# A change to a kernel

A Trainium2 kernel in raw Bass. Each change is traced through the code before it is run; then its result is given, and at the end why.

## The inputs

From the reference program:

~~~python
D_MODEL = 1024
BATCH = 1
SEQ = 1024
DEPTH = 1
N_META = 16
SSM_WIDTH = 1024
SSM_GROUP = 16
SSM_GROUPS = SSM_WIDTH // SSM_GROUP
SSM_STATE = 64
DT_MIN = 1e-3
DT_MAX = 1e-1
HGRN_WIDTH = 1024
HGRN_HEAD_DIM = 128
HGRN_HEADS = HGRN_WIDTH // HGRN_HEAD_DIM
HGRN_CHUNK = 16
D_FF = 2816
CONV_WIDTH = 3
EPS = 1e-6
IN_COLS = SSM_WIDTH + 4 * HGRN_WIDTH + 2 * D_MODEL
DEPTH_2 = 2
GRID_W = 64
CTX_LEN = 256
POOL_WINDOWS = (2, 4, 8, 16)
POOL_GROUPS = len(POOL_WINDOWS)
POOL_GROUP_DIM = D_MODEL // 8
POOL_WIDTH = POOL_GROUPS * POOL_GROUP_DIM
SGU_HEADS = 4
SGU_HEAD_DIM = D_MODEL // 8
SGU_WIDTH = SGU_HEADS * SGU_HEAD_DIM
CHUNK = 128
AB_IN = 2 * POOL_WIDTH + 3 * SGU_WIDTH
AB_MIX = POOL_WIDTH + SGU_WIDTH
FNET_HEADS = 4
FNET_HEAD_DIM = D_MODEL // 8
FNET_WIDTH = FNET_HEADS * FNET_HEAD_DIM
MLA_HEADS = 8
QK_NOPE = 64
QK_ROPE = 32
V_DIM = 64
Q_LORA = D_MODEL // 4
KV_LORA = D_MODEL // 8
MLA_WIDTH = MLA_HEADS * V_DIM
CD_MIX = FNET_WIDTH + MLA_WIDTH
Q_BLOCK = 128
def setup_inputs(seed=0):
    out = dict(first_inputs(seed))
    for name, value in second_inputs(seed + 1).items():
        if name != "x":
            out[name + "_2"] = value
    return out
def setup_inputs(seed=0):
    import zlib
    import numpy as np
    out = dict(_drawn_inputs(seed))
    spreads = {}
    factors = {'mix_norm_g': 3.55,
     'ssm_lambda_re': 64.0,
     'ssm_lambda_im': 3.138,
     'ssm_log_dt': 3.21,
     'ssm_b_re': 4.493,
     'ssm_b_im': 4.443,
     'ssm_c_re': 4.468,
     'ssm_c_im': 4.458,
     'hgrn_norm_g': 8.0,
     'ffn_norm_g': 4.077,
     'conv_b': 7.816,
     'final_norm_g': 2.891,
     'ctx_2': 8.0,
     'c_ctx_2': 8.0,
     'ab_b_mod_2': 8.0,
     'ab_pool_scale_2': 8.0,
     'ab_sgu_b_2': 8.0,
     'ab_ln_b_2': 5.548,
     'cd_b_mod_2': 8.0,
     'cd_q_norm_2': 8.0,
     'cd_kv_norm_2': 8.0,
     'cd_w_q_up_2': 8.0,
     'cd_w_kv_up_2': 4.381,
     'cd_ln_b_2': 5.703,
     'cd_fnet_w_2': 2.93}
    for name, (base, spread) in spreads.items():
        noise = np.random.default_rng([zlib.crc32(name.encode()), seed]).standard_normal(out[name].shape)
        drawn = base * np.exp(spread * noise) if base else spread * noise
        out[name] = __import__('jax').numpy.asarray(drawn.astype(out[name].dtype))
    for name, factor in factors.items():
        out[name] = (out[name] * factor).astype(out[name].dtype)
    return out
~~~

## The kernel

This version passes the check below. Parts that the changes do not touch are left out, as marked.

~~~python
from contextlib import ExitStack, contextmanager
import numpy as np
import concourse.bass as bass
from concourse import mybir
F32 = mybir.dt.float32
F32R = mybir.dt.float32r
ACT = mybir.ActivationFunctionType
ALU = mybir.AluOpType
AX = mybir.AxisListType
P = 128
D = 1024
# ... lines 12 to 17 stand in the diff
NCH = T1 // TAU
NPAIR = G // 2
HH = 8
CH = 32
NC = T1 // CH
# ... lines 23 to 28 left out
NH, NOPE, ROPE, VD = 8, 64, 32, 64
QL, KVL = 256, 128
class Halves:
    def __init__(self, first, second):
        self.parts, self.half = (first, second), first.shape[1]
    def __getitem__(self, key):
# ... lines 35 to 49 stand in the diff
    def __enter__(self):
        return self
    def sb(self, name, shape, dt=F32):
        return self.ctx.enter_context(self.nc.sbuf_tensor(f"{self.name}_{name}", list(shape), dt))
    def ps(self, name, shape, dt=F32):
        return self.ctx.enter_context(self.nc.psum_tensor(f"{self.name}_{name}", list(shape), dt))
    def sem(self, name):
        s = self.nc.alloc_semaphore(f"{self.name}_{name}")
        self.sems.append(s)
        return s
# ... lines 60 to 64 left out
class Chain:
    def __init__(self, eng, sem, n=0):
        self.eng, self.sem, self.n = eng, sem, n
    def inc(self, ins):
        ins.then_inc(self.sem, 1)
        self.n = self.n + 1
        return self.n
    def do(self, ins):
        self.eng.wait_ge(self.sem, self.inc(ins))
    @contextmanager
    def loop(self, trips, per):
        base = self.n
        with self.eng.Fori(0, trips) as i:
# ... lines 78 to 95 stand in the diff
        places = stage or [ph.sb(f"wstage{j}", (P, kt * P)) for j in range(2)]
        stage = [s[:, 0:kt * P] for s in places]
        early = 16 if warm else 0
# ... lines 99 to 106 stand in the diff
        high_ready, low_ready = ph.sem("high_ready"), ph.sem("low_ready")
        psum_full, psum_free = ph.sem("psum_full"), ph.sem("psum_free")
        out_ready = ph.sem("out_ready")
        act_step, dve_step = ph.sem("act_step"), ph.sem("dve_step")
# ... lines 111 to 117 stand in the diff
        half = mt // 2
        ns = len(sides)
        with nc.Block() as block:
            @block.sync
            def _(sp):
                def load(m, j, i):
# ... lines 124 to 134 stand in the diff
                    load_sides(j, j)
                if half > 1:
                    with sp.Fori(0, half - 1) as i:
                        for j in range(2):
                            sp.wait_ge(low_ready, 2 * i + j + 1)
                            load(2 * i + j + 2, j, i)
                        for j in range(2 if ns or store is not None else 0):
# ... lines 142 to 144 left out
                if following is not None:
                    for j in range(2):
                        sp.wait_ge(low_ready, mt - 1 + j)
                        k = following.shape[-1]
                        sp.dma_start(places[j][:, 0:k], following[j]).then_inc(w_landed[j], 16)
                for j in range(2):
                    put(mt - 2 + j, j)
                if following is not None:
                    for j in range(2):
                        sp.wait_ge(w_landed[j], 16 * (half + 1) - early)
                if store is not None:
                    for j in range(2):
                        sp.wait_ge(out_stored[j], 16 * half)
            @block.tensor
            def _(pe):
                with pe.Fori(0, half) as i:
# ... lines 161 to 167 stand in the diff
                def high(m, j, i):
                    if not (warm and isinstance(i, int) and i == 0):
                        act.wait_ge(w_landed[j], 16 * (i + 1) - early)
                    act.activation(wh[j][:, :], stage[j], ACT.Copy).then_inc(high_ready, 1)
                def one(m, j, i):
                    act.wait_ge(psum_full, m + 1)
# ... lines 174 to 176 left out
                if half > 1:
                    with ch.loop(half - 1, int(2 * steps[0])) as i:
# ... lines 179 to 184 left out
            def _(dve):
                ch = Chain(dve, dve_step)
                def low(m, j, i):
                    dve.wait_ge(high_ready, m + 1)
                    dve.tensor_tensor(wl[j][:, :], stage[j], wh[j][:, :].bitcast(F32),
                                      ALU.subtract).then_inc(low_ready, 1)
                def one(m, j, i):
                    dve.wait_ge(psum_full, m + 1)
                    if store is not None and i is not None:
# ... lines 194 to 199 stand in the diff
                    dve.wait_ge(psum_full, j + 1)
                    dve_epi(dve, j, j, 0, ch)
                    if half > 1:
                        low(j + 2, j, 1)
                if half > 2:
                    base = ch.n
                    with dve.Fori(1, half - 1) as i:
                        ch.n = base + (i - 1) * int(2 * steps[1])
# ... lines 208 to 210 left out
                    ch.n = base + (half - 2) * int(2 * steps[1])
                if half > 1:
                    for j in range(2):
                        one(mt - 2 + j, j, half - 1)
            if extra is not None:
                extra(block, e)
# ... lines 217 to 223 stand in the diff
        with nc.Block() as block:
# ... lines 225 to 237 stand in the diff
    act.activation(out, out, ACT.Exp, scale=-0.5).then_inc(sem, 1)
def prepare_input(nc, c, x_in, x, acc):
    with Phase(nc, "pre") as ph:
        t = [ph.sb(f"t{j}", (P, T1)) for j in range(2)]
        s = [ph.sb(f"s{j}", (P, T1)) for j in range(2)]
        v = ph.sb("v", (P, T1))
        landed = [ph.sem(f"landed{j}") for j in range(2)]
        squared, used, step = ph.sem("squared"), ph.sem("used"), ph.sem("step")
        with nc.Block() as block:
            @block.sync
            def _(sp):
                for m in range(DT):
                    if m >= 2:
                        sp.wait_ge(used, m - 1)
                    sp.dma_start(t[m % 2][:, :], x_in[m]).then_inc(landed[m % 2], 16)
            @block.scalar
            def _(act):
                for m in range(DT):
                    act.wait_ge(landed[m % 2], 16 * (m // 2 + 1))
                    if m >= 2:
                        act.wait_ge(used, m - 1)
                    act.activation(s[m % 2][:, :], t[m % 2][:, :], ACT.Square).then_inc(squared, 1)
            @block.vector
            def _(dve):
                ch = Chain(dve, step)
                for m in range(DT):
                    dve.wait_ge(landed[m % 2], 16 * (m // 2 + 1))
                    ch.do(dve.tensor_scalar(v[:, :], t[m % 2][:, :], c["mix_g"][:, m:m + 1], None, ALU.mult))
                    ch.do(split(dve, ch, x[0][:, m, :], x[1][:, m, :], v[:, :]))
                    dve.wait_ge(squared, m + 1)
                    if m == 0:
                        ins = dve.tensor_copy(acc[:, :], s[0][:, :])
                    else:
                        ins = dve.tensor_tensor(acc[:, :], acc[:, :], s[m % 2][:, :], ALU.add)
                    ins.then_inc(used, 1)
                    dve.wait_ge(used, m + 1)
def epi_scale_store(scale):
    def epi(e):
# ... lines 276 to 286 stand in the diff
        return act, dve
    return epi, (0, 1)
def epi_gate(add):
    def epi(e):
        gate = [e.ph.sb(f"gate{j}", (P, e.n)) for j in range(2)]
        gate_ready = e.ph.sem("gate_ready")
        def act(eng, m, j, i, ch):
            eng.wait_ge(e.side_landed[0][j], 16 * (i + 1))
# ... lines 295 to 309 stand in the diff
def epi_glu(x):
    def epi(e):
        gate = [e.ph.sb(f"gate{j}", (P, e.n)) for j in range(2)]
        gate_ready = e.ph.sem("gate_ready")
        def act(eng, m, j, i, ch):
            eng.activation(sview(gate[j][:, :], e.n), pview(e.ps[j], e.n), ACT.Sigmoid).then_inc(gate_ready, 1)
        def dve(eng, m, j, i, ch):
            eng.wait_ge(gate_ready, m + 1)
# ... lines 318 to 324 stand in the diff
def epi_residual_norm(x, g, acc):
    def epi(e):
        sq = [e.ph.sb(f"sq{j}", (P, e.n)) for j in range(2)]
        v = e.ph.sb("v", (P, e.n))
# ... lines 329 to 349 stand in the diff
class Order:
    def __init__(self, *names):
        self.names = names
    def at(self, i, name):
        return i * len(self.names) + self.names.index(name) + 1
def hgrn(nc, c, t, pin, x, mod):
    MT = 6 * DT
    MS, MB = MT // HH, 4
# ... lines 358 to 362 left out
    AB = Order("k_rows", "silu", "square", "raw", "log_square", "root")
    PF = Order("v_turned", "scores")
    PB = Order("k_turned", "out", "norm")
    with Phase(nc, "hgrn") as ph:
# ... lines 367 to 372 left out
        raw, square, root = w("raw"), w("square"), w("root")
        gx, warm = w("gx", NC), w("warm", 1)
        cond, mb, mw = ph.sb("cond", (P, DT, 2)), w("mod_bias", MT), [w(f"mod_w{j}", DT * P) for j in range(MB)]
        vt = ph.sb("vt", (P, 9, P))
        kt = ph.sb("kt", (P, 8, 4, P))
# ... lines 378 to 385 left out
        landed = {n: ph.sem(f"{n}_landed") for n in "qfvo"}
# ... lines 387 to 389 left out
        kv_full, kv_used, zeroed = ph.sem("kv_full"), ph.sem("kv_used"), ph.sem("zeroed")
        cond_in, cond_ready, mod_step = ph.sem("cond_in"), ph.sem("cond_ready"), ph.sem("mod_step")
        mod_in, mod_used = [ph.sem(f"mod_w_in{j}") for j in range(MB)], ph.sem("mod_w_used")
        def steps(eng, step):
# ... lines 394 to 398 left out
        with nc.Block() as block:
            @block.sync
            def _(sp):
                def load(n, buf, sec, h):
                    sp.dma_start(buf[:, :], pin[h + sec * DT]).then_inc(landed[n], 16)
# ... lines 404 to 425 left out
                sp.dma_start(mb[:, :], t["b_mod"]).then_inc(cond_in, 16)
# ... lines 427 to 442 left out
            def _(act):
                def gate(h):
                    act.wait_ge(landed["f"], 16 * (h + 1))
# ... lines 446 to 449 left out
                def exponentials(h, j):
                    act.wait_ge(vf, VF.at(h, "g_b"))
                    act.activation(e1[:, :], fp[:, :], ACT.Exp).then_inc(af, 1)
                    act.activation(e2[:, :], fp[:, :], ACT.Exp, scale=-1.0).then_inc(af, 1)
# ... lines 454 to 458 left out
                def k_rows(h):
                    act.wait_ge(pb, PB.at(h, "k_turned"))
                    for u in range(2):
                        r = CH * u
                        ins = act.activation(kt[r:r + CH, :, u, :],
                                             flat[r:r + CH, 0:1024].rearrange("p (b x) -> p b x", x=P), ACT.Copy)
                    ins.then_inc(ab, 1)
                def step(h, j, last):
# ... lines 467 to 471 left out
                    act.wait_ge(landed["o"], 16 * (h + 1))
# ... lines 473 to 476 left out
                    act.activation(square[:, :], po[:, 0:T1], ACT.Square).then_inc(ab, 1)
                    act.activation(raw[:, :], po[:, 0:T1], ACT.Copy).then_inc(ab, 1)
# ... lines 479 to 493 left out
            def _(pe):
                def turn_v(h):
                    pe.wait_ge(landed["v"], 16 * (h + 1))
# ... lines 497 to 516 left out
                def step(h, j, last):
# ... lines 518 to 548 left out
                    pe.wait_ge(ab, AB.at(h, "raw"))
# ... lines 550 to 638 left out
        landed = [ph.sem(f"landed{j}") for j in range(2)]
# ... lines 640 to 672 left out
def s5(nc, c, t, pin, up, yc):
    NP, NQ = NPAIR, 8
    with Phase(nc, "s5") as outer:
# ... lines 676 to 682 left out
        with Phase(nc, "s5w") as ph:
# ... lines 684 to 700 left out
            landed, step, sc = ph.sem("landed"), ph.sem("vector_step"), ph.sem("scalar_step")
            zeroed, w_ready, ker_ready = ph.sem("zeroed"), ph.sem("w_ready"), ph.sem("kernel_ready")
# ... lines 703 to 709 left out
            with nc.Block() as block:
# ... lines 711 to 762 left out
                def _(dve):
# ... lines 764 to 846 left out
                    dve.memset(toep[:, :, :, :], 0.0).then_inc(zeroed, 1)
                    dve.wait_ge(zeroed, 3)
                    dve.sem_inc(zeroed, 1)
                    for n in range(8):
# ... lines 851 to 855 left out
                        ins.then_inc(made_even, 1)
# ... lines 857 to 887 left out
        with Phase(nc, "s5m") as ph:
# ... lines 889 to 895 left out
            step, zeroed = ph.sem("vector_step"), ph.sem("zeroed")
# ... lines 897 to 902 left out
            with nc.Block() as block:
                @block.sync
                def _(sp):
                    for n in range(rounds):
                        for par in range(2):
                            sp.wait_ge(gelu, NT * (2 * n + par + 1))
# ... lines 909 to 968 left out
                def _(dve):
                    ch = Chain(dve, step)
                    tt = dve.tensor_tensor
                    def turns(n):
# ... lines 973 to 981 left out
                        while k < NCH - 1:
                            m = min(k, NCH - 1 - k)
                            s = slice(1, m + 1)
                            d = slice(k + 1, k + 1 + m)
# ... lines 986 to 992 left out
                            ch.do(tt(wi[:, :, d], u, v, ALU.add))
                            k *= 2
                    def turned_back(n):
                        for trip, (a, b) in enumerate(trips):
                            f = NT * n + trip
# ... lines 998 to 1000 left out
                            s = slice(a, b)
# ... lines 1002 to 1009 left out
                            ch.do(tt(er[:, s, :], t1[:, s, :], t2[:, s, :], ALU.add))
                    def states_of(n):
                        wr, wi = w_re[n % 2], w_im[n % 2]
                        for e in (er, ei):
                            flat = e[:, :, :].rearrange("p a c -> p (a c)")
                            ch.do(dve.tensor_tensor_scan(flat, dec[:, :, :].rearrange("p a c -> p (a c)"), flat, 0.0,
                                                         ALU.mult, ALU.add))
                        w = slice(0, NCH - 1)
                        ch.inc(tt(t1[:, :, w], er[:, :, w], wr[:, :, w], ALU.mult))
                        ch.do(tt(t2[:, :, w], ei[:, :, w], wi[:, :, w], ALU.mult))
                        if n:
                            dve.wait_ge(y_full, 2 * NT * n)
# ... lines 1022 to 1024 left out
                        ch.do(tt(si[:, :, 1:], t1[:, :, w], t2[:, :, w], ALU.add))
                        dve.sem_inc(states, 1)
                    dve.memset(sr[:, :, 0:1], 0.0).then_inc(zeroed, 1)
                    dve.memset(si[:, :, 0:1], 0.0).then_inc(zeroed, 1)
                    dve.wait_ge(zeroed, 2)
                    for n in range(rounds):
                        turns(n)
                        turned_back(n)
# ... lines 1033 to 1063 stand in the diff
def epi_residual():
    def epi(e):
        def act(eng, m, j, i, ch):
# ... lines 1067 to 1073 stand in the diff
        return act, dve
    return epi, (0, 1)
def epi_gated_residual(mod, n):
    def epi(e):
        scaled = [e.ph.sb(f"scaled{j}", (P, n)) for j in range(2)]
        scaled_ready = e.ph.sem("scaled_ready")
        def act(eng, m, j, i, ch):
            eng.wait_ge(e.side_landed[0][j], 16 * (i + 1))
            eng.activation(scaled[j][:, :], e.side[0][j][:, :], ACT.Copy, scale=ALPHA).then_inc(scaled_ready, 1)
        def dve(eng, m, j, i, ch):
            eng.wait_ge(scaled_ready, m + 1)
            for s, (a, b) in enumerate(((0, SEQ), (SEQ, n))[:1 if n == SEQ else 2]):
                ins = eng.scalar_tensor_tensor(out=e.out[j][:, a:b], in0=e.ps[j][:, a:b],
                                               scalar=mod[:, bass.ds(m + 2 * DT, 1), s],
                                               in1=scaled[j][:, a:b], op0=ALU.mult, op1=ALU.add)
                ch.do(ins)
# ... lines 1090 to 1092 left out
    return epi, (0, 1 if n == SEQ else 2)
def modulate(act, sem, done, mod, m, x, v, h, n):
    for s, (a, b) in enumerate(((0, SEQ), (SEQ, n))):
        act.activation(h[:, a:b], v[:, a:b], ACT.Identity, bias=mod[:, m, s:s + 1],
                       scale=mod[:, DT + m, s:s + 1]).then_inc(sem, 1)
    act.wait_ge(sem, done + 2)
    act.activation(x[0][:, m, :], h[:, :], ACT.Copy).then_inc(sem, 1)
def finish_first(nc, c, hd, ctx, x1, rms, mod, x):
    with Phase(nc, "finish") as ph:
        NB = 4
# ... lines 1103 to 1105 left out
        landed = [ph.sem(f"landed{j}") for j in range(NB)]
        stored = [ph.sem(f"stored{j}") for j in range(NB)]
        normed, modulated, low = ph.sem("normed"), ph.sem("modulated"), ph.sem("low")
        with nc.Block() as block:
            @block.sync
            def _(sp):
                def load(m):
                    j = m % NB
                    sp.dma_start(a[j][:, :], hd[m]).then_inc(landed[j], 16)
                    sp.dma_start(v[j][:, SEQ:], ctx[m]).then_inc(landed[j], 16)
                for m in range(NB):
                    load(m)
                for m in range(DT):
                    sp.wait_ge(normed, m + 1)
                    sp.dma_start(x1[m], v[m % NB][:, :]).then_inc(stored[m % NB], 16)
                    if m + NB < DT:
# ... lines 1122 to 1127 left out
            def _(dve):
                for m in range(DT + 1):
# ... lines 1130 to 1137 left out
                    dve.wait_ge(landed[j], 32 * (m // NB + 1))
                    dve.scalar_tensor_tensor(out=v[j][:, 0:SEQ], in0=a[j][:, META:META + SEQ],
                                             scalar=c["final_g"][:, m:m + 1], in1=rms[:, META:META + SEQ],
                                             op0=ALU.mult, op1=ALU.mult).then_inc(normed, 1)
            @block.scalar
            def _(act):
                for m in range(DT):
                    act.wait_ge(normed, m + 1)
                    act.wait_ge(landed[m % NB], 32 * (m // NB + 1))
# ... lines 1147 to 1149 left out
def layer_norm(nc, name, c, vd, n, g, b, out, mod=None, x=None):
    with Phase(nc, name) as ph:
# ... lines 1152 to 1154 left out
        sq = [ph.sb(f"sq{j}", (P, n)) for j in range(2)]
        ps = ph.ps("mean_sum", (P, 1536))
        pq = ph.ps("square_sum", (P, 1536))
        landed = [ph.sem(f"landed{m}") for m in range(DT)]
        summed, centred, squared, sq_used, rooted = (ph.sem(s) for s in ("summed", "centred", "squared", "sq_used",
                                                                         "rooted"))
        step, done, stored = ph.sem("step"), ph.sem("done"), ph.sem("stored")
        with nc.Block() as block:
            @block.sync
            def _(sp):
                for m in range(DT):
                    sp.dma_start(v[:, m, :], vd[m]).then_inc(landed[m], 16)
# ... lines 1167 to 1171 left out
            def _(pe):
                for m in range(DT):
                    pe.wait_ge(landed[m], 16)
# ... lines 1175 to 1178 left out
                for m in range(DT):
                    pe.wait_ge(squared, m + 1)
# ... lines 1181 to 1185 left out
            def _(act):
                act.wait_ge(summed, 1)
                act.activation(mean[:, :], ps[:, 0:n], ACT.Copy, scale=1.0 / D).then_inc(summed, 1)
                for m in range(DT):
# ... lines 1190 to 1192 left out
                    act.activation(sq[m % 2][:, :], v[:, m, :], ACT.Square).then_inc(squared, 1)
# ... lines 1194 to 1201 left out
            def _(dve):
                ch = Chain(dve, step)
                dve.wait_ge(summed, 2)
                for m in range(DT):
                    dve.wait_ge(landed[m], 16)
                    dve.tensor_tensor(v[:, m, :], v[:, m, :], mean[:, :], ALU.subtract).then_inc(centred, 1)
                dve.wait_ge(rooted, 2)
                dve.wait_ge(centred, DT)
                for m in range(DT + 1):
                    if m < DT:
                        ch.do(dve.scalar_tensor_tensor(out=v[:, m, :], in0=v[:, m, :], scalar=g[:, m:m + 1],
                                                       in1=root[:, :], op0=ALU.mult, op1=ALU.mult))
                        dve.tensor_scalar(v[:, m, :], v[:, m, :], b[:, m:m + 1], None, ALU.add).then_inc(done, 1)
# ... lines 1215 to 1219 left out
def pool_and_gate(nc, c, t, z, x):
    NCK = T2 // P
    PAD, W = 8, 8 + SEQ + 16 + CTX + 8
    with Phase(nc, "mixer") as ph:
        a, ga, inv = ph.sb("a", (P, T2)), ph.sb("ga", (P, T2)), ph.sb("inv", (P, T2))
        pad = ph.sb("pad", (P, W))
        s = [ph.sb(f"s{k}", (P, W)) for k in range(4)]
        d, sga = ph.sb("d", (P, T2)), ph.sb("silu_a", (P, T2))
        pw, scale = ph.sb("pool_w", (P, 4, P)), ph.sb("pool_scale", (P, 4))
# ... lines 1229 to 1233 left out
        ps = ph.ps("pooled", (P, 1536))
# ... lines 1235 to 1239 left out
        step, zeroed, rooted = ph.sem("step"), ph.sem("zeroed"), ph.sem("rooted")
# ... lines 1241 to 1244 left out
        with nc.Block() as block:
# ... lines 1246 to 1267 left out
            def _(act):
                for g in range(4):
                    act.wait_ge(stats, g + 1)
                    act.activation(root[:, :], mv[:, :, 1], ACT.Sqrt, bias=c["eps"][:, 0:1]).then_inc(rooted, 1)
# ... lines 1272 to 1302 left out
            def _(dve):
                ch = Chain(dve, step)
                tt = dve.tensor_tensor
                for b in [pad] + s:
                    dve.memset(b[:, :], 0.0).then_inc(zeroed, 1)
                dve.wait_ge(zeroed, 5)
                dve.wait_ge(small, 64)
                for g in range(4):
# ... lines 1311 to 1332 left out
                    dve.wait_ge(rooted, g + 1)
# ... lines 1334 to 1370 left out
        landed, g_landed = ([ph.sem(f"{n}{j}") for j in range(2)] for n in ("f_in_landed", "gate_landed"))
        first, first_out, second, second_out = (ph.sem(n) for n in ("first", "first_out", "second", "second_out"))
# ... lines 1373 to 1462 left out
def mla_operands(nc, c, t, z, zk, qc, kc, vc, room):
    QT = QL // P
# ... lines 1465 to 1471 left out
        sq = [ph.sb(f"sq{k}", (P, SEQ)) for k in range(QT)] + [ph.sb("sq_kv", (P, T2))]
# ... lines 1473 to 1476 left out
        landed, squared, summed, rooted, normed = (ph.sem(n) for n in ("landed", "squared", "summed", "rooted",
                                                                       "normed"))
# ... lines 1479 to 1566 left out
def attention(nc, c, z, qc, kc, vc, x, room):
# ... lines 1568 to 1571 left out
    scale = float(KD) ** -0.5
    with Phase(nc, "attn") as ph:
# ... lines 1574 to 1583 left out
        zeroed, scored, maxed, rows_made, rows_out = (ph.sem(n) for n in (
# ... lines 1585 to 1587 left out
        step, landed, back, back_used, silu = (ph.sem(n) for n in ("step", "landed", "back", "back_used", "silu"))
        with nc.Block() as block:
            @block.sync
            def _(sp):
                for m in range(4):
                    sp.dma_start(dg[:, m, :], z[10 + m]).then_inc(landed, 16)
            @block.tensor
            def _(pe):
# ... lines 1596 to 1635 left out
                pe.wait_ge(zeroed, 2)
# ... lines 1637 to 1664 left out
            def _(act):
                def rows(h):
                    act.wait_ge(rows_made, h + 1)
                    act.activation(qc[KD:KD + 1, h, :], pa[KD:KD + 1, 0:SEQ], ACT.Copy,
                                   scale=-1.0).then_inc(rows_out, 1)
                act.wait_ge(landed, 64)
# ... lines 1671 to 1673 left out
                for h in range(NH):
                    for k in range(NKT):
                        if h + 1 < NH and k == NQT:
                            rows(h + 1)
                        for b in range(2):
# ... lines 1679 to 1682 left out
                            act.activation(pt[u % PROB_RING][:, :], pb[u % SCORE_RING][:, :], ACT.Exp,
                                           scale=scale).then_inc(exped, 1)
            @block.vector
            def _(dve):
# ... lines 1687 to 1691 left out
                def normalise(h):
                    for b in range(2):
# ... lines 1694 to 1696 left out
                        ins = dve.tensor_tensor(o[:, HQ * b:HQ * (b + 1), VD * h:VD * (h + 1)], sums[:, :, 0:VD],
                                                rr[:, :].unsqueeze(2).broadcast_to([P, HQ, VD]), ALU.mult)
                        ins.then_inc(normal, 1)
# ... lines 1700 to 1706 left out
                dve.memset(mx[:, 0:KD], 0.0).then_inc(zeroed, 1)
                dve.memset(zero[:, :], 0.0).then_inc(zeroed, 1)
# ... lines 1709 to 1720 left out
def setup(nc, ph, t, c):
# ... lines 1722 to 1728 left out
    with Phase(nc, "setup") as s:
        m, e0, e1 = (s.sb(n, (P, HH)) for n in ("m", "e0", "e1"))
        landed, step, ex = s.sem("landed"), s.sem("step"), s.sem("exponentials")
        with nc.Block() as block:
            @block.sync
            def _(sp):
                for n, sh in shapes.items():
                    sp.dma_start(c[n][:], t[n]).then_inc(landed, 16)
                sp.wait_ge(landed, 16 * len(shapes))
            @block.vector
            def _(dve):
                ch = Chain(dve, step)
                dve.memset(c["ones"][:, :], 1.0)
                dve.memset(c["eps"][:, :], EPS)
                dve.wait_ge(landed, 16 * len(shapes))
# ... lines 1744 to 1748 left out
                ch.do(dve.tensor_tensor(e1[:, :], e0[:, :], e1[:, :], ALU.add))
                ch.do(dve.reciprocal(e1[:, :], e1[:, :]))
                ch.do(dve.tensor_tensor(c["lb"][:, :], e0[:, :], e1[:, :], ALU.mult))
                ch.do(dve.tensor_scalar(c["one_minus_lb"][:, :], c["lb"][:, :], -1.0, 1.0, ALU.mult, ALU.add))
# ... lines 1753 to 1757 left out
def build(nc, t):
    def scratch(name, tiles, n):
        return nc.dram_tensor(name, (tiles, P, n), F32, kind="Internal").ap()
    t["p"] = scratch("p", 7 * DT, T1)
    t["y_glu"] = scratch("y_glu", DT, T1)
    t["mb"] = scratch("mb", DT, T1)
# ... lines 1764 to 1767 left out
    own = lambda s, a, m: a[m]
# ... lines 1769 to 1772 left out
    with Phase(nc, "mix") as outer:
        rms = outer.sb("inverse_rms", (P, T1))
        acc = outer.sb("squares", (P, T1))
        xa = pair(outer, "z", DT, T1)
# ... lines 1777 to 1789 stand in the diff
        t["y_chunks"] = scratch("y_chunks", DT, T1)
        s5(nc, c, t, t["p"], t["u_chunks"], t["y_chunks"])
        with Phase(nc, "first") as outer:
            xa, xb = pair(outer, "operand_a", DT, T1), pair(outer, "operand_b", DT, T1)
# ... lines 1794 to 1816 stand in the diff
        t["x1"], t["x2"] = scratch("x1", DT, T2), scratch("x2", DT, T2)
        t["v"], t["abz"] = scratch("v", DT, T2), scratch("abz", 20, T2)
        t["v_out"] = scratch("v_out", DT, SEQ)
# ... lines 1820 to 1826 stand in the diff
    with Phase(nc, "abm") as inner:
        xb = pair(inner, "operand", DT, T2)
        pool_and_gate(nc, c, t, t["abz"], xb)
        epi, steps = epi_gated_residual(mod, T2)
        dense(nc, "ab_out", t["ab_w_out"], DT, DT, xb, T2, epi, sides=(t["x1"],), side_at=own,
              store=lambda m: t["v"][m], steps=steps)
    with Phase(nc, "cdx") as inner:
        xa = pair(inner, "operand", DT, T2)
        stage = [inner.sb(f"weights{j}", (P, DT * P)) for j in range(2)]
        layer_norm(nc, "ab_norm", c, t["v"], T2, c["ab_g"], c["ab_b"], t["x2"], mod2, xa)
        epi, steps = epi_scale_store(None)
        dense(nc, "cd_in", t["cd_w_in"], 14, DT, xa, SEQ, epi, store=lambda m: t["cdz"][m], steps=steps,
              stage=stage, following=t["cd_w_kv"])
        epi, steps = epi_scale_store(None)
        dense(nc, "cd_kv", t["cd_w_kv"], 2, DT, xa, T2, epi, store=lambda m: t["cdk"][m], steps=steps,
              stage=stage, warm=True)
    with Phase(nc, "cdm") as inner:
# ... lines 1844 to 1850 left out
        with Phase(nc, "cdo") as o:
            xf = pair(o, "spectrum", 4, SEQ)
            fourier(nc, c, t, t["cdz"], xf)
            epi, steps = epi_gated_residual(mod2, SEQ)
            dense(nc, "cd_out", t["cd_w_out"], DT, DT, [Halves(xf[j], xv[j]) for j in range(2)], SEQ, epi,
                  sides=(t["x2"],), side_at=lambda s, a, m: a[m][:, 0:SEQ], store=lambda m: t["v_out"][m],
                  steps=steps)
# ... lines 1858 to 1863 left out
def layout(a):
    f = np.float32
    o = {}
    xt = np.zeros((DT, P, T1), f)
    xt[:, :, :META] = a["meta_tokens"].T.reshape(DT, P, META)
    xt[:, :, META:META + SEQ] = a["x"][0].T.reshape(DT, P, SEQ)
    o["xt"] = xt
# ... lines 1871 to 1874 left out
    for n, k in (("w_in", "w_in"), ("w_hgrn_proj", "w_hgrn_proj"), ("w_glu", "ssm_w_glu"),
# ... lines 1876 to 1889 left out
    o["w_up"] = np.ascontiguousarray(weight_tiles(a["w_up"][0])[order])
# ... lines 1891 to 1893 left out
        o[f"w_down{n}"] = weight_tiles(a["w_down"][0][r0:r1])
# ... lines 1895 to 1957 left out
~~~

## The check

Each version is built for the chip and then run in the instruction-level simulator with its race detector on. The run must end, and the outputs must be finite and agree with the reference within bounds. A version can fail by a data race, a semaphore race, a deadlock, NaN or inf, wrong values, a read of memory that it has not written, or a refusal by the build. The simulator fills memory that was never written with NaN and refuses most reads of bytes that still belong to an earlier tile.

## Change 1, to the kernel above

~~~diff
--- before.py
+++ after.py
@@ -12,6 +12,7 @@
 DT = D // P
 SEQ, META = 1024, 16
 T1 = 1056
+NT, NM, FIRST = 1044, 1026, META - 2
 EPS = 1e-6
 G, SG, SS = 64, 16, 64
 TAU = 8
@@ -35,15 +36,16 @@
         p, k, n = key
         return self.parts[k // self.half][p, k % self.half, n]
 def pieces(n):
-    if n == T1:
-        return [(b, 352 * b, 352) for b in range(3)]
+    if n in (NT, NM, T1):
+        w = n // 3
+        return [(b, w * b, w) for b in range(3)]
     return [(b, 512 * b, min(512, n - 512 * b)) for b in range((n + 511) // 512)]
 def pview(ps, n):
-    if n == T1:
-        return ps.rearrange("p (b x) -> p b x", b=3)[:, :, 0:352]
+    if n in (NT, NM, T1):
+        return ps.rearrange("p (b x) -> p b x", b=3)[:, :, 0:n // 3]
     return ps[:, 0:n]
 def sview(ap, n):
-    return ap.rearrange("p (b x) -> p b x", b=3) if n == T1 else ap
+    return ap.rearrange("p (b x) -> p b x", b=3) if n in (NT, NM, T1) else ap
 class Phase:
     def __init__(self, nc, name):
         self.nc, self.name, self.ctx, self.sems = nc, name, ExitStack(), []
@@ -78,18 +80,18 @@
             self.n = base + i * per
             yield i
         self.n = base + trips * per
-def split_matmuls(pe, ps, wh, wl, xh, xl, kt, n):
+def split_matmuls(pe, ps, wh, wl, xh, xl, kt, n, first):
     mm = None
     for b, c0, w in pieces(n):
         o = ps[:, 512 * b:512 * b + w]
         for k in range(kt):
             terms = ((wh, xh), (wl, xh), (wh, xl))
             for t, (a, x) in enumerate(terms):
-                mm = pe.matmul(o, a[:, k * P:(k + 1) * P], x[:, k, c0:c0 + w],
+                mm = pe.matmul(o, a[:, k * P:(k + 1) * P], x[:, k, first + c0:first + c0 + w],
                                start=(k == 0 and t == 0), stop=(k == kt - 1 and t == 2))
     return mm
 def dense(nc, name, weights, mt, kt, x, n, epi, sides=(), side_at=None, store=None, extra=None, steps=(0, 0),
-          off=0, stage=None, warm=False, following=None):
+          off=0, stage=None, warm=False, following=None, first=0, pad=0):
     assert mt % 2 == 0
     weights = weights[off:off + mt]
     with Phase(nc, name) as ph:
@@ -99,8 +101,9 @@
         wh = [ph.sb(f"whigh{j}", (P, kt * P), F32R) for j in range(2)]
         wl = [ph.sb(f"wlow{j}", (P, kt * P), F32R) for j in range(2)]
         side = [[ph.sb(f"side{s}_{j}", (P, n)) for j in range(2)] for s in range(len(sides))]
-        out = [ph.sb(f"out{j}", (P, n)) for j in range(2)]
+        out = [ph.sb(f"out{j}", (P, n + pad)) for j in range(2)]
         ps = [ph.ps(f"psum{j}", (P, 1536)) for j in range(2)]
+        zeroed = ph.sem("pad_zeroed")
         w_landed = [ph.sem(f"weights_landed{j}") for j in range(2)]
         side_landed = [[ph.sem(f"side{s}_landed{j}") for j in range(2)] for s in range(len(sides))]
         out_stored = [ph.sem(f"out_stored{j}") for j in range(2)]
@@ -111,7 +114,7 @@
         class E:
             pass
         e = E()
-        e.ph, e.side, e.out, e.ps, e.n = ph, side, out, ps, n
+        e.ph, e.side, e.out, e.ps, e.n, e.cols = ph, side, [o[:, 0:n] for o in out], ps, n, slice(first, first + n)
         e.psum_free, e.out_ready, e.act_step, e.dve_step = psum_free, out_ready, act_step, dve_step
         e.psum_full, e.side_landed = psum_full, side_landed
         act_epi, dve_epi = epi(e)
@@ -124,11 +127,11 @@
                     sp.dma_start(stage[j], weights[m]).then_inc(w_landed[j], 16)
                 def load_sides(m, j):
                     for s in range(ns):
-                        sp.dma_start(side[s][j][:, :], side_at(s, sides[s], m)).then_inc(side_landed[s][j], 16)
+                        sp.dma_start(side[s][j][:, :], side_at(s, sides[s], m)[:, first:first + n]).then_inc(side_landed[s][j], 16)
                 def put(m, j):
                     if store is not None:
                         sp.wait_ge(out_ready, m + 1)
-                        sp.dma_start(store(m), out[j][:, :]).then_inc(out_stored[j], 16)
+                        sp.dma_start(store(m)[:, first:first + n + pad], out[j][:, :]).then_inc(out_stored[j], 16)
                 for j in range(2):
                     if not warm:
                         load(j, j, 0)
@@ -161,7 +164,7 @@
                     for j in range(2):
                         pe.wait_ge(low_ready, 2 * i + j + 1)
                         pe.wait_ge(psum_free, 2 * i + j + 1)
-                        split_matmuls(pe, ps[j], wh[j], wl[j], x[0], x[1], kt, n).then_inc(psum_full, 1)
+                        split_matmuls(pe, ps[j], wh[j], wl[j], x[0], x[1], kt, n, first).then_inc(psum_full, 1)
             @block.scalar
             def _(act):
                 ch = Chain(act, act_step)
@@ -194,6 +197,10 @@
                         dve.wait_ge(out_stored[j], 16 * i)
                     dve_epi(dve, m, j, i, ch)
                 dve.sem_inc(psum_free, 2)
+                if pad:
+                    for j in range(2):
+                        dve.memset(out[j][:, n:n + pad], 0.0).then_inc(zeroed, 1)
+                    dve.wait_ge(zeroed, 2)
                 for j in range(2):
                     low(j, j, 0)
                 for j in range(2):
@@ -217,7 +224,7 @@
 def split(dve, ch, hi, lo, v):
     ch.do(dve.tensor_scalar(hi, v, 1.0, None, ALU.mult))
     return dve.tensor_tensor(lo, v, hi.bitcast(F32), ALU.subtract)
-def inverse_rms(nc, name, acc, out, rows, c, n):
+def inverse_rms(nc, name, acc, out, rows, c, n, first=0):
     with Phase(nc, name) as ph:
         ps = ph.ps("sum", (P, 1536))
         summed, rooted = ph.sem("summed"), ph.sem("rooted")
@@ -225,13 +232,13 @@
             @block.tensor
             def _(pe):
                 for b, c0, w in pieces(n):
-                    mm = pe.matmul(ps[:, 512 * b:512 * b + w], c["ones"][:, :], acc[:, c0:c0 + w],
+                    mm = pe.matmul(ps[:, 512 * b:512 * b + w], c["ones"][:, :], acc[:, first + c0:first + c0 + w],
                                    start=True, stop=True)
                 mm.then_inc(summed, 1)
             @block.scalar
             def _(act):
                 act.wait_ge(summed, 1)
-                inverse_root(act, sview(out[:, :], n), pview(ps, n), c["eps"][:, 0:1], 1.0 / rows, rooted)
+                inverse_root(act, sview(out[:, first:first + n], n), pview(ps, n), c["eps"][:, 0:1], 1.0 / rows, rooted)
 def inverse_root(act, out, mean_square, eps, scale, sem, n=0):
     act.activation(out, mean_square, ACT.Ln, bias=eps, scale=scale).then_inc(sem, 1)
     act.wait_ge(sem, n + 1)
@@ -276,11 +283,11 @@
         def act(eng, m, j, i, ch):
             pass
         def dve(eng, m, j, i, ch):
-            o = sview(e.out[j][:, :], e.n)
+            o = sview(e.out[j], e.n)
             if scale is None:
                 ins = eng.tensor_copy(o, pview(e.ps[j], e.n))
             else:
-                ins = eng.tensor_tensor(o, pview(e.ps[j], e.n), sview(scale[:, :], e.n), ALU.mult)
+                ins = eng.tensor_tensor(o, pview(e.ps[j], e.n), sview(scale[:, e.cols], e.n), ALU.mult)
             ch.do(ins)
             eng.sem_inc(e.psum_free, 1)
             eng.sem_inc(e.out_ready, 1)
@@ -295,15 +302,15 @@
             eng.activation(gate[j][:, :], e.side[0][j][:, :], ACT.Sigmoid).then_inc(gate_ready, 1)
         def dve(eng, m, j, i, ch):
             eng.wait_ge(gate_ready, m + 1)
-            ch.do(eng.tensor_tensor(sview(e.out[j][:, :], e.n), pview(e.ps[j], e.n),
+            ch.do(eng.tensor_tensor(sview(e.out[j], e.n), pview(e.ps[j], e.n),
                                     sview(gate[j][:, :], e.n), ALU.mult))
             eng.sem_inc(e.psum_free, 1)
             if add is None:
                 eng.sem_inc(e.out_ready, 1)
                 return
             eng.wait_ge(e.side_landed[1][j], 16 * (i + 1))
-            ch.do(eng.tensor_tensor(e.out[j][:, :], e.out[j][:, :], e.side[1][j][:, :], ALU.add))
-            ch.do(split(eng, ch, add[0][:, m, :], add[1][:, m, :], e.out[j][:, :]))
+            ch.do(eng.tensor_tensor(e.out[j], e.out[j], e.side[1][j][:, :], ALU.add))
+            ch.do(split(eng, ch, add[0][:, m, e.cols], add[1][:, m, e.cols], e.out[j]))
             eng.sem_inc(e.out_ready, 1)
         return act, dve
     return epi, ((0, 1) if add is None else (0, 4))
@@ -318,7 +325,7 @@
             eng.sem_inc(e.psum_free, 1)
             eng.wait_ge(e.side_landed[0][j], 16 * (i + 1))
             ch.do(eng.tensor_tensor(gate[j][:, :], e.side[0][j][:, :], gate[j][:, :], ALU.mult))
-            ch.do(split(eng, ch, x[0][:, m, :], x[1][:, m, :], gate[j][:, :]))
+            ch.do(split(eng, ch, x[0][:, m, e.cols], x[1][:, m, e.cols], gate[j][:, :]))
             eng.sem_inc(e.out_ready, 1)
         return act, dve
     return epi, (0, 3)
@@ -329,21 +336,21 @@
         sum_ready, squared = e.ph.sem("sum_ready"), e.ph.sem("squared")
         def act(eng, m, j, i, ch):
             eng.wait_ge(sum_ready, m + 1)
-            eng.activation(sq[j][:, :], e.out[j][:, :], ACT.Square).then_inc(squared, 1)
+            eng.activation(sq[j][:, :], e.out[j], ACT.Square).then_inc(squared, 1)
         def dve(eng, m, j, i, ch):
             eng.wait_ge(e.side_landed[0][j], 16 * (i + 1))
-            ch.do(eng.tensor_tensor(sview(e.out[j][:, :], e.n), pview(e.ps[j], e.n),
+            ch.do(eng.tensor_tensor(sview(e.out[j], e.n), pview(e.ps[j], e.n),
                                     sview(e.side[0][j][:, :], e.n), ALU.add))
             eng.sem_inc(e.psum_free, 1)
             eng.sem_inc(sum_ready, 1)
             if x is not None:
-                ch.do(eng.tensor_scalar(v[:, :], e.out[j][:, :], g[:, bass.ds(m, 1)], None, ALU.mult))
-                ch.do(split(eng, ch, x[0][:, m, :], x[1][:, m, :], v[:, :]))
+                ch.do(eng.tensor_scalar(v[:, :], e.out[j], g[:, bass.ds(m, 1)], None, ALU.mult))
+                ch.do(split(eng, ch, x[0][:, m, e.cols], x[1][:, m, e.cols], v[:, :]))
             eng.wait_ge(squared, m + 1)
             if isinstance(m, int) and m == 0:
-                ch.do(eng.tensor_copy(acc[:, :], sq[j][:, :]))
+                ch.do(eng.tensor_copy(acc[:, e.cols], sq[j][:, :]))
             else:
-                ch.do(eng.tensor_tensor(acc[:, :], acc[:, :], sq[j][:, :], ALU.add))
+                ch.do(eng.tensor_tensor(acc[:, e.cols], acc[:, e.cols], sq[j][:, :], ALU.add))
             eng.sem_inc(e.out_ready, 1)
         return act, dve
     return epi, (0, 5 if x is not None else 2)
@@ -1033,31 +1040,30 @@
                         states_of(n)
 def epi_conv(rms, conv, x, off):
     def epi(e):
-        raw = [e.ph.sb(f"raw{j}", (P, T1 + 2)) for j in range(2)]
-        cv = [e.ph.sb(f"conv{j}", (P, T1)) for j in range(2)]
-        gate = e.ph.sb("gate", (P, T1))
-        conv_ready, gate_ready, zeroed = e.ph.sem("conv_ready"), e.ph.sem("gate_ready"), e.ph.sem("zeroed")
+        n = e.n - 2
+        cols = slice(e.cols.start + 2, e.cols.stop)
+        raw = [e.ph.sb(f"raw{j}", (P, e.n)) for j in range(2)]
+        cv = [e.ph.sb(f"conv{j}", (P, n)) for j in range(2)]
+        gate = e.ph.sb("gate", (P, n))
+        conv_ready, gate_ready = e.ph.sem("conv_ready"), e.ph.sem("gate_ready")
         def act(eng, m, j, i, ch):
             if j == 0:
                 eng.wait_ge(conv_ready, i + 1)
                 eng.activation(gate[:, :], cv[0][:, :], ACT.Silu).then_inc(gate_ready, 1)
         def dve(eng, m, j, i, ch):
-            if isinstance(m, int) and m == j:
-                eng.memset(raw[j][:, 0:2], 0.0).then_inc(zeroed, 1)
-                eng.wait_ge(zeroed, m + 1)
-            ch.do(eng.tensor_tensor(sview(raw[j][:, 2:], T1), pview(e.ps[j], T1), sview(rms[:, :], T1), ALU.mult))
+            ch.do(eng.tensor_tensor(sview(raw[j][:, :], e.n), pview(e.ps[j], e.n), sview(rms[:, e.cols], e.n), ALU.mult))
             eng.sem_inc(e.psum_free, 1)
             col = lambda k: conv[:, bass.ds(m + off, 1), k]
             ch.do(eng.tensor_scalar(cv[j][:, :], raw[j][:, 2:], col(2), col(3), ALU.mult, ALU.add))
             for k in (1, 0):
-                ch.do(eng.scalar_tensor_tensor(out=cv[j][:, :], in0=raw[j][:, k:k + T1], scalar=col(k),
+                ch.do(eng.scalar_tensor_tensor(out=cv[j][:, :], in0=raw[j][:, k:k + n], scalar=col(k),
                                                in1=cv[j][:, :], op0=ALU.mult, op1=ALU.add))
             if j == 0:
                 eng.sem_inc(conv_ready, 1)
             else:
                 eng.wait_ge(gate_ready, i + 1)
                 ch.do(eng.tensor_tensor(cv[1][:, :], gate[:, :], cv[1][:, :], ALU.mult))
-                ch.do(split(eng, ch, x[0][:, i, :], x[1][:, i, :], cv[1][:, :]))
+                ch.do(split(eng, ch, x[0][:, i, cols], x[1][:, i, cols], cv[1][:, :]))
             eng.sem_inc(e.out_ready, 1)
         return act, dve
     return epi, (0, 5.5)
@@ -1067,7 +1073,7 @@
             pass
         def dve(eng, m, j, i, ch):
             eng.wait_ge(e.side_landed[0][j], 16 * (i + 1))
-            ch.do(eng.tensor_tensor(sview(e.out[j][:, :], e.n), pview(e.ps[j], e.n),
+            ch.do(eng.tensor_tensor(sview(e.out[j], e.n), pview(e.ps[j], e.n),
                                     sview(e.side[0][j][:, :], e.n), ALU.add))
             eng.sem_inc(e.psum_free, 1)
             eng.sem_inc(e.out_ready, 1)
@@ -1777,13 +1783,13 @@
         prepare_input(nc, c, t["xt"], xa, acc)
         inverse_rms(nc, "mix_rms", acc, rms, D, c, T1)
         epi, steps = epi_scale_store(rms)
-        dense(nc, "w_in", t["w_in"], 7 * DT, DT, xa, T1, epi, store=lambda m: t["p"][m], steps=steps)
+        dense(nc, "w_in", t["w_in"], 7 * DT, DT, xa, NT, epi, store=lambda m: t["p"][m], steps=steps, pad=T1 - NT)
     with Phase(nc, "yb") as outer:
         xb = pair(outer, "yb", DT, T1)
         hgrn(nc, c, t, t["p"], xb, mods)
         epi, steps = epi_gate(None)
-        dense(nc, "hgrn_proj", t["w_hgrn_proj"], DT, DT, xb, T1, epi, sides=(t["p"],),
-              side_at=lambda s, a, m: a[m + 6 * DT], store=lambda m: t["mb"][m], steps=steps)
+        dense(nc, "hgrn_proj", t["w_hgrn_proj"], DT, DT, xb, NM, epi, sides=(t["p"],),
+              side_at=lambda s, a, m: a[m + 6 * DT], store=lambda m: t["mb"][m], steps=steps, first=FIRST)
     with Phase(nc, "first_norms") as norms:
         rms = norms.sb("inverse_rms", (P, T1))
         t["u_chunks"] = scratch("u_chunks", DT, T1)
@@ -1794,23 +1800,24 @@
             stage = [outer.sb(f"weights{j}", (P, DT * P)) for j in range(2)]
             split_y(nc, t["y_chunks"], t["y_glu"], xa)
             epi, steps = epi_glu(xb)
-            dense(nc, "glu", t["w_glu"], DT, DT, xa, T1, epi, sides=(t["y_glu"],), side_at=own, steps=steps,
-                  stage=stage, following=t["w_ssm_proj"])
+            dense(nc, "glu", t["w_glu"], DT, DT, xa, NM, epi, sides=(t["y_glu"],), side_at=own, steps=steps,
+                  first=FIRST, stage=stage, following=t["w_ssm_proj"])
             epi, steps = epi_gate(xa)
-            dense(nc, "ssm_proj", t["w_ssm_proj"], DT, DT, xb, T1, epi, sides=(t["p"], t["mb"]),
+            dense(nc, "ssm_proj", t["w_ssm_proj"], DT, DT, xb, NM, epi, sides=(t["p"], t["mb"]), first=FIRST,
                   side_at=lambda s, a, m: a[m + 5 * DT] if s == 0 else a[m], steps=steps, stage=stage, warm=True,
                   following=t["w_out"])
             epi, steps = epi_residual_norm(xb, c["ffn_g"], rms)
-            dense(nc, "w_out", t["w_out"], DT, DT, xa, T1, epi, sides=(t["xt"],), side_at=own,
+            dense(nc, "w_out", t["w_out"], DT, DT, xa, NM, epi, sides=(t["xt"],), side_at=own, first=FIRST,
                   store=lambda m: t["h"][m], steps=steps, stage=stage, warm=True, following=t["w_up"])
-            inverse_rms(nc, "ffn_rms", rms, rms, D, c, T1)
+            inverse_rms(nc, "ffn_rms", rms, rms, D, c, NM, FIRST)
             f0, last = 0, 2
             for n, k in enumerate((8, 8, 6)):
                 epi, steps = epi_conv(rms, c["conv"], xa, 2 * f0)
-                dense(nc, f"up{n}", t["w_up"], 2 * k, DT, xb, T1, epi, steps=steps, off=2 * f0, stage=stage, warm=True,
+                dense(nc, f"up{n}", t["w_up"], 2 * k, DT, xb, NM, epi, steps=steps, off=2 * f0, stage=stage, warm=True,
+                      first=FIRST,
                       following=t[f"w_down{n}"])
                 epi, steps = epi_residual() if n < last else epi_residual_norm(None, None, rms)
-                dense(nc, f"down{n}", t[f"w_down{n}"], DT, k, xa, T1, epi, sides=(t["h"],), side_at=own,
+                dense(nc, f"down{n}", t[f"w_down{n}"], DT, k, xa, SEQ, epi, sides=(t["h"],), side_at=own, first=META,
                       store=lambda m: t["h"][m], steps=steps, stage=stage, warm=True,
                       following=t["w_up"][2 * (f0 + k):] if n < last else None)
                 f0 += k
@@ -1820,7 +1827,7 @@
         t["cdz"], t["cdk"] = scratch("cdz", 14, SEQ), scratch("cdk", 2, T2)
         with Phase(nc, "abx") as inner:
             xa = pair(inner, "operand", DT, T2)
-            inverse_rms(nc, "final_rms", rms, rms, D, c, T1)
+            inverse_rms(nc, "final_rms", rms, rms, D, c, SEQ, META)
             finish_first(nc, c, t["h"], t["ctx"], t["x1"], rms, mod, xa)
             epi, steps = epi_scale_store(None)
             dense(nc, "ab_in", t["ab_w_in"], 20, DT, xa, T2, epi, store=lambda m: t["abz"][m], steps=steps)
~~~

### Trace

1. Hunks in order.
   - Constants `NT=1044`, `NM=1026`, `FIRST=14`.
   - `pieces`, `pview`, `sview`: three-way split for NT, NM and T1.
   - `split_matmuls`: moving operand shifted by `first`.
   - `dense`: new `first` and `pad`, `out` of n+pad columns, semaphore `pad_zeroed`, `e.out` as slices, `e.cols`, sliced side loads and stores, a pad memset.
   - `inverse_rms`: `first`.
   - Epilogues scale_store, gate, glu, residual_norm and residual: `e.cols` and `e.out[j]`.
   - `epi_conv`: n = e.n-2, its zero memset and semaphore removed.
   - Calls: w_in uses NT with pad 12. hgrn_proj, glu, ssm_proj, w_out and up use NM from 14. down uses SEQ from 16. ffn_rms covers (1026, 14), final_rms covers (1024, 16).

2. Split and PSUM. 1044/3 = 348, 1026/3 = 342, 1056/3 = 352. `pieces(1026)` gives (0,0,342), (1,342,342), (2,684,342). Outputs start at fp32 columns 0, 512 and 1024 of a 1536-column tile, so each stays within one 2 KiB bank, as the Trainium skill's PSUM page requires. `pview` reads `[:, :, 0:342]` of the same three banks. For n = 1024, pieces are two of 512 and `pview` is `ps[:, 0:1024]`. Neither 1024 nor T2 (1024+256 = 1280) is in the tuple, so those calls are unaffected. Matmul widths are even and FIRST is even, so operands start on 4-byte (indeed 8-byte) boundaries. Closed.

3. w_in, n = 1044, pad = 12. `out` is (P,1056) and `e.out[j]` is columns 0:1044. Does the store read unwritten bytes? `dve.memset(out[j][:, n:n + pad], 0.0).then_inc(zeroed, 1)` runs for j = 0 and 1, and `dve.wait_ge(zeroed, 2)` follows before the first `low`. The first `eng.sem_inc(e.out_ready, 1)` comes later on the same queue, and `put` waits `out_ready` at m+1. The chain memset, zeroed, out_ready, DMA is complete. Later trips write only 0:1044, after `out_stored`, so the pad remains zero. With pad 0 nothing increments `zeroed` and nothing waits on it.

4. Are the zeros right? `xt` is zero beyond 1040, so its product with the gain is zero and the old `p` columns 1040 to 1055 were zero times a finite rms. Columns 1040 to 1043 are still computed as zero and 1044 to 1055 are memset. `p` is written in full, as hgrn's whole-row `pin` loads need. Scale is `rms[:, 0:1044]`, written over T1 by mix_rms. Closed.

5. hgrn_proj. Side is p[48+m][:,14:1040], 1026 columns into (P,1026); store is mb[:,14:1040]. The printed reader of `mb` is ssm_proj with the same 14:1040. glu reads xa at 14+c0, last piece 698:1040; side y_glu is cut alike. `epi_glu` writes xb 14:1040 and ssm_proj reads xb 14:1040. ssm_proj writes xa 14:1040 and w_out reads that range. Each producer covers its consumer.

6. w_out. `acc[:, e.cols]` is rms[:,14:1040]: a copy at m = 0, adds afterwards. `inverse_rms(..., NM, FIRST)` reads 14:356, 356:698 and 698:1040. ACT waits `summed` before overwriting the same columns in place, and the increment is on the last matmul; the Trainium skill's TensorE page states that matmuls complete in program order. Closed.

7. `epi_conv`. raw is (P,1026), holding tokens 14 to 1039, all written by one tensor_tensor. cv column c uses raw c+2, c+1 and c, so column 0 is token 16 with tokens 15 and 14. That is the causal width-3 filter over real meta tokens. The old zeros stood before token 0, which is no longer computed. Slice `raw[:, k:k+1024]` ends at 1025 for k = 1. The removed memset goes together with its only wait, `eng.wait_ge(zeroed, m + 1)`. Chain count: j = 0 has 4, j = 1 has 4+1+2 = 7, total 11 = 2*5.5. xa is written at cols 16:1040.

8. down. It reads xa 16:1040 in pieces 16:528 and 528:1040. Side h and store are 16:1040; h was written 14:1040. For `up1`, rms 14:1040 is still intact because down0 uses `epi_residual`. In down2 `acc` is rms 16:1040, after the last up phase. Chain counts stay 2 for `epi_residual_norm(None, None, rms)` and 1 for `epi_residual`. final_rms reads and writes 16:1040. Closed.

9. Default calls. `first=0` gives `[:, 0:n]` on rows at least n wide, so cd_out's `a[m][:, 0:SEQ][:, 0:1024]` is unchanged. `e.out[j][:, a:b]` in gated_residual slices columns 0:n. `Halves` receives (p, k, slice), as before. Buffers shrink or stay equal: w_in's `out` is still 1056.

10. Does any reader take h columns that nothing writes now? `finish_first` loads `sp.dma_start(a[j][:, :], hd[m])` with `t["h"]`. The scratch declaration and the shape of `a` are in left-out lines, but the old full-T1 stores imply rows of 1056. Columns 0:14 and 1040:1056 of h are now written by no printed line, so this whole-row copy moves them. The consumer is `in0=a[j][:, META:META + SEQ]`, columns 16:1040, and `rms[:, META:META + SEQ]`. No printed arithmetic touches the stale columns; they end in `a`. Left-out ACT lines 1147 to 1149 wait on `normed`, and x1 is stored from `v`. If the DMA itself is treated as a use of unwritten memory, this fails as such a read; if only values reaching arithmetic or outputs count, it is harmless.

11. Weighing. Synchronisation, counts, shapes and token alignment all close, and every value used in arithmetic is written first. The one exposure is step 10, a copy of 30 unused columns per row. Its bytes stop at `in0=a[j][:, META:META + SEQ]`, which makes a pass somewhat likelier than not. The main alternative is a refused read of never-written DRAM in finish_first.

Verdict before the run: it passes the check (chance of passing: 57 in 100).

### Result

The version produced NaN or inf.

~~~text
NonfiniteError: h has 3840 nan elements, 2.840909090909091%
~~~

## Trying a fix

Step 10 found this. The message's 3840 NaN elements are 128 × 30 columns of `h`; its 2.84 percent makes the whole 128 × 1056, one `hd[m]` tile. The load must read only `META:META + SEQ`, which the final `down2` stores. No other printed load has the slip.

~~~diff
--- before.py
+++ after.py
@@ -1118,5 +1118,5 @@
                 def load(m):
                     j = m % NB
-                    sp.dma_start(a[j][:, :], hd[m]).then_inc(landed[j], 16)
+                    sp.dma_start(a[j][:, META:META + SEQ], hd[m][:, META:META + SEQ]).then_inc(landed[j], 16)
                     sp.dma_start(v[j][:, SEQ:], ctx[m]).then_inc(landed[j], 16)
                 for m in range(NB):
~~~

The load now moves columns 16:1040 of `h`, all written, into the same columns of `a[j]`, which the printed `scalar_tensor_tensor` reads. The increment stays 16, so the waits at 32 still hold, and no space changes. The remaining risk is a left-out line that reads other columns of `a` or `h`, or a later fault that the stop in `finish_first` hid. Both look unlikely, since the later calls keep their ranges. Chance of passing: 92 in 100.

The patched version passed the check.

The pass confirms that loading columns 16:1040 removes the read of unwritten `h`; the patched version was not run on a chip. The patch drops only columns that no printed arithmetic uses, so by the printed code the computed values stay the same and it only quiets the check; it adds no wait and gives up no part of the change. "The load must read only `META:META + SEQ`" is too strict: 14:1040 would also do, as `w_out` stores those columns.

## Why change 1 failed

The check tests the source operand of a DMA, whether or not the values are used. The message names `h` and no instruction; the rule is inferred from its count, which fits one `hd[m]` tile, and from the pass with only that load changed. In the kernel before the change, stores over all of T1 protected the load.

On a chip the 30 columns would only be copied into `a`. The printed consumer takes `in0=a[j][:, META:META + SEQ]`, and the patched version, which leaves the rest of `a` unloaded, passes. By the code only the checker objects; no chip run shows it.

The trace in hindsight. Step 10 found the exact load and the exact columns, then left the verdict hanging on "if only values reaching arithmetic or outputs count, it is harmless". Step 11 resolved that in favour of a pass, although it named a refused read in `finish_first` as the main alternative. What was assumed without checking is that a DMA source is not itself a tested read.

The stated check includes "a read of memory that it has not written" and "NaN or inf", with never-written memory filled with NaN. The load reads such columns by the trace's own count and no schedule writes them first, so step 10 should have outranked the clean steps.

The 342-column pieces of step 2 and the 11 chain increments per pair of step 7 hold on recount.

To carry over. When a change narrows the columns that a DRAM scratch tensor receives, check every later DMA that reads that tensor against the columns that are still written: in this simulator copying a never-written column fails even if nothing computes with it.
